# A change to a kernel

A Trainium2 kernel in raw Bass. Each change is traced through the code before it is run; then its result is given, and at the end why.

## The inputs

From the reference program:

~~~python
D_MODEL = 1024
BATCH = 1
SEQ = 512
DEPTH = 2
N_A_LAYERS = DEPTH // 2
N_B_LAYERS = DEPTH - N_A_LAYERS
D_FF = 2816
RMS_EPS = 1e-6
RWKV_HEAD_DIM = 64
RWKV_HEADS = D_MODEL // RWKV_HEAD_DIM
D_DECAY_LORA = 64
D_AAA_LORA = 64
D_MV_LORA = 32
D_GATE_LORA = 64
GN_EPS = 64e-5
DIL_GROUPS = ((128, 1), (512, 4), (2048, 16))
N_GROUPS = len(DIL_GROUPS)
ATTN_HEAD_DIM = 64
ATTN_HEADS = D_MODEL // ATTN_HEAD_DIM
Q_WIDTH = N_GROUPS * ATTN_HEADS * ATTN_HEAD_DIM
NEG_INF = -1e30
kernel_name = "rwkv7_yoco_dilated_macaron"
_drawn_inputs = setup_inputs
def setup_inputs(seed: int = 0) -> dict:
    key = jax.random.key(seed)
    ks = iter(jax.random.split(key, 40))
    f32 = jnp.float32
    D, F, NA, NB = D_MODEL, D_FF, N_A_LAYERS, N_B_LAYERS
    H, N = RWKV_HEADS, RWKV_HEAD_DIM
    def nrm(shape, scale):
        return jax.random.normal(next(ks), shape, f32) * scale
    def gain(shape):
        return 1.0 + nrm(shape, 0.02)
    def unif(shape, lo, hi):
        return jax.random.uniform(next(ks), shape, f32, lo, hi)
    return {
        "x": nrm((BATCH, SEQ, D), 1.0),
        "ffn_norm": gain((DEPTH, 2, D)),
        "ffn_w_in": nrm((DEPTH, 2, D, 2 * F), D ** -0.5),
        "ffn_w_out": nrm((DEPTH, 2, F, D), F ** -0.5),
        "mix_norm": gain((DEPTH, D)),
        "rwkv_mu": unif((NA, 6, D), 0.0, 1.0),
        "rwkv_w_rkv": nrm((NA, 3, D, D), D ** -0.5),
        "rwkv_w0": unif((NA, D), -5.0, -1.0),
        "rwkv_w1": nrm((NA, D, D_DECAY_LORA), D ** -0.5),
        "rwkv_w2": nrm((NA, D_DECAY_LORA, D), 0.1 * D_DECAY_LORA ** -0.5),
        "rwkv_a0": nrm((NA, D), 0.1),
        "rwkv_a1": nrm((NA, D, D_AAA_LORA), D ** -0.5),
        "rwkv_a2": nrm((NA, D_AAA_LORA, D), 0.5 * D_AAA_LORA ** -0.5),
        "rwkv_v0": 1.0 + nrm((NA - 1, D), 0.1),
        "rwkv_v1": nrm((NA - 1, D, D_MV_LORA), D ** -0.5),
        "rwkv_v2": nrm((NA - 1, D_MV_LORA, D), 0.5 * D_MV_LORA ** -0.5),
        "rwkv_g1": nrm((NA, D, D_GATE_LORA), D ** -0.5),
        "rwkv_g2": nrm((NA, D_GATE_LORA, D), D_GATE_LORA ** -0.5),
        "rwkv_k_k": 0.85 + nrm((NA, D), 0.05),
        "rwkv_k_a": 1.0 + nrm((NA, D), 0.05),
        "rwkv_r_k": nrm((NA, H, N), 0.1),
        "rwkv_ln_w": gain((NA, D)),
        "rwkv_ln_b": nrm((NA, D), 0.02),
        "rwkv_w_o": nrm((NA, D, D), D ** -0.5),
        "kv_norm": gain((D,)),
        "w_kv": nrm((D, 2 * Q_WIDTH), D ** -0.5),
        "k_norm": gain((N_GROUPS, ATTN_HEAD_DIM)),
        "attn_w_q": nrm((NB, D, Q_WIDTH), D ** -0.5),
        "q_norm": gain((NB, N_GROUPS, ATTN_HEAD_DIM)),
        "attn_w_o": nrm((NB, ATTN_HEADS * ATTN_HEAD_DIM, D), (ATTN_HEADS * ATTN_HEAD_DIM) ** -0.5),
    }
def setup_inputs(seed=0):
    import zlib
    import numpy as np
    out = dict(_drawn_inputs(seed))
    spreads = {}
    factors = {'ffn_norm': 3.323,
     'mix_norm': 2.884,
     'rwkv_w1': 8.0,
     'rwkv_w2': 8.0,
     'rwkv_k_k': 3.06,
     'rwkv_ln_w': 5.329,
     'rwkv_ln_b': 5.223,
     'kv_norm': 8.0,
     'k_norm': 8.0,
     'q_norm': 8.0}
    for name, (base, spread) in spreads.items():
        noise = np.random.default_rng([zlib.crc32(name.encode()), seed]).standard_normal(out[name].shape)
        drawn = base * np.exp(spread * noise) if base else spread * noise
        out[name] = __import__('jax').numpy.asarray(drawn.astype(out[name].dtype))
    for name, factor in factors.items():
        out[name] = (out[name] * factor).astype(out[name].dtype)
    return out
~~~

## The kernel

This version passes the check below. Parts that the changes do not touch are left out, as marked.

~~~python
from contextlib import ExitStack
import numpy as np
import concourse.bass as bass
from concourse import mybir
F32 = mybir.dt.float32
F32R = mybir.dt.float32r
ALU = mybir.AluOpType
ACT = mybir.ActivationFunctionType
AX = mybir.AxisListType
BF16 = mybir.dt.bfloat16
NEG = -1e30
P = 128
SLOTS = 4
LEAD = SLOTS - 1
CHUNK = 1024
KV_PHASE = 3
LEVELS = 6
ORDER = """
# ... lines 19 to 25 left out
    bs-1.0 state+0.1 lift+0.5 kk+2.0 inv-1.3 zs-2.5 decay-2.5 pend+0.0 ylo-1.0 gp-2.0 decay-2.6 zs-2.6
# ... lines 27 to 29 left out
EARLY = ("zwza", "tw", "ta", "dec", "undec", "pscan", "uscan", "pend", "tk", "kkp", "kk", "kka", "kp", "ara", "arr",
# ... lines 31 to 33 left out
def rwkv_steps(pairs, chunks):
    order = []
    for entry in ORDER.split():
        place, n = entry.split(".")
        at = max(place.find("+"), place.find("-"))
        order.append((place[:at], int(place[at:]), int(n)))
    steps = []
    for i in range(-3, pairs + 3):
        for kind, ahead, n in order:
# ... lines 43 to 45 left out
            elif q == pairs and kind in SPLIT_AT:
# ... lines 47 to 49 left out
    last = max(steps.index(("s", pairs - 1, chunks - 1)), steps.index(("gp", pairs - 2, 0)),
               steps.index(("ytp", pairs - 2, 0)))
# ... lines 52 to 56 left out
def build(nc, a, out, lo=0, upto=99):
    x_in = a["x"]
    _, T, D = x_in.shape
    KT = D // P
    FF = a["ffn_w_out"].shape[2]
    FT = FF // P
    TB = T // P
    EPS = 1e-6
    GROUPS = FT // 2
    G_CHUNKS = KT // 2
    FFN_CHUNKS = GROUPS * G_CHUNKS + FT
    assert T == 512 and D == 1024 and FT % 2 == 0 and GROUPS % 2 == 1 and (FT - 2) % SLOTS == 0
    ctx = ExitStack()
    with ctx:
        def sb(name, shape, dt=F32):
            return ctx.enter_context(nc.sbuf_tensor(name, shape, dt))
        def sem(name):
            return ctx.enter_context(nc.semaphore(name))
        GN_EPS = 64e-5
        psum = ctx.enter_context(nc.psum_tensor("bank", [P, 8, 512], F32))
        bank = [psum[:, i, :] for i in range(8)]
        def tensors(stack, **shapes):
            return [stack.enter_context(nc.sbuf_tensor(n, [P, *sh], dt)) for n, (sh, dt) in shapes.items()]
        CH, HD = 64, 64
        NC, UNITS = T // CH, 2 * TB
# ... lines 82 to 84 left out
        x, w_hi, ident, ones, par, stat, umask, lmask, ident2, head_ind = tensors(
            ctx, x=((KT, T), F32), w_hi=((SLOTS, CHUNK), F32R), ident=((P,), F32), ones=((P,), F32),
# ... lines 87 to 93 left out
        w_lo, square, ssq, rstd, diag = tensors(
            ctx, w_lo=((SLOTS, CHUNK), F32R), square=((2, T), F32), ssq=((T,), F32), rstd=((T,), F32),
            diag=((TB, P), F32))
        with ExitStack() as c:
            xg_hi, xg_lo, hid_hi, hid_lo, gate, up = tensors(
                c, xg_hi=((KT, T), F32R), xg_lo=((KT, T), F32R), hid_hi=((FT, T), F32R), hid_lo=((FT, T), F32R),
# ... lines 100 to 102 left out
        with ExitStack() as c:
# ... lines 104 to 107 left out
            with ExitStack() as c2:
                (tw, ta, dec, undec, resets, pcum, yt, ysq, ys, state, decayed, zs, cst, bs, units_k, ktok, inv_u, ln_w, bv,
                 _, ar, sel, ucum, kk, tk, pend) = tensors(
# ... lines 111 to 115 left out
                    sel=((KT, P), F32), ucum=((NC, CH + 1), F32), kk=((T,), F32), tk=((T,), F32), pend=((3, NC), F32))
# ... lines 117 to 122 left out
        NG = a["k_norm"].shape[0]
        HEADS = D // HD
        with ExitStack() as c:
# ... lines 126 to 130 left out
            with ExitStack() as c3:
                (spread_w,) = tensors(c3, spread_w=((2, 2, TB, 2, HD), F32))
# ... lines 133 to 156 left out
        for name in ("kv_norm", "rwkv_w0", "rwkv_a0", "rwkv_k_k", "rwkv_k_a", "rwkv_r_k", "rwkv_ln_w", "rwkv_ln_b"):
# ... lines 158 to 160 left out
            elif name != "kv_norm":
# ... lines 162 to 191 left out
        EVENTS = dict(
            exps=2, scan=4, kk=1, tk=1, kka=1, kp=1, ar=2, bk=2, pend=1, rk=1, bs=1,
# ... lines 194 to 196 left out
        S = {name: sem(f"rwkv_{name}") for name in EVENTS}
# ... lines 198 to 202 left out
        par_turned = sem("par_turned")
        par_ready = sem("par_ready")
        x_turned = sem("x_turned")
        id_zero = sem("id_zero")
        const_ready = sem("const_ready")
        w_landed = [[sem(f"w_landed{i}_{h}") for h in range(2)] for i in range(SLOTS)]
        w_hi_ready = sem("w_hi_ready")
        w_lo_ready = sem("w_lo_ready")
        w_used = sem("w_used")
        x_new = sem("x_new")
        sq_ready = sem("sq_ready")
        ssq_ready = sem("ssq_ready")
        xg_hi_ready = sem("xg_hi_ready")
        xg_lo_ready = sem("xg_lo_ready")
        ms_ready = sem("ms_ready")
        var_ready = sem("var_ready")
        inv_ready = sem("inv_ready")
        root_ready = sem("root_ready")
        diag_ready = sem("diag_ready")
        spread_done = sem("spread_done")
        rstd_ready = sem("rstd_ready")
        rstd_step = sem("rstd_step")
        squares_spread = sem("squares_spread")
        gate_scaled = sem("gate_scaled")
        up_scaled = sem("up_scaled")
        silu_done = sem("silu_done")
        hid_done = sem("hid_done")
        hid_hi_ready = sem("hid_hi_ready")
        hid_lo_ready = sem("hid_lo_ready")
        out_done = sem("out_done")
        y_turned = sem("y_turned")
        y_ready = sem("y_ready")
        y_right_ready = sem("y_right_ready")
        y_stored = sem("y_stored")
        stored = [sem(f"stored{i}") for i in range(2)]
        keys_landed = [[sem(f"keys_landed{i}_{g}") for g in range(3)] for i in range(2)]
        values_landed = [[sem(f"values_landed{i}_{g}") for g in range(3)] for i in range(2)]
        (staged_even, staged_odd, v_even, v_odd, group_normed, group_turned, group_squared, group_summed,
         group_inv, group_var, group_root, gains_ready, attn_mask_step, attn_const, negmax_ready,
         scores_done, p_ready, pv_done, converted, merged, exps_ready, weights_ready,
         w_spread, weighted, o_hi_ready, o_lo_ready, spread_source, picked_done) = [sem(n) for n in (
             "staged_even", "staged_odd", "v_even", "v_odd", "group_normed", "group_turned",
             "group_squared", "group_summed", "group_inv", "group_var", "group_root", "gains_ready", "attn_mask_step",
             "attn_const", "negmax_ready", "scores_done", "p_ready", "pv_done", "converted", "merged",
             "exps_ready", "weights_ready", "w_spread", "weighted", "o_hi_ready", "o_lo_ready", "spread_source", "picked_done")]
        u_copied = [sem(f"u_copied{f}") for f in range(2)]
        turn_done = [sem(f"turn_done{i}") for i in range(2)]
        turn_read = [sem(f"turn_read{i}") for i in range(2)]
        def plus(const, i, step):
            return const if i is None else i * step + const
        def load_chunk(sp, c, halves, i=None, step=0):
            s = c % SLOTS
            if i is not None or c >= SLOTS:
                sp.wait_ge(w_lo_ready, plus(c - SLOTS + 1, i, step))
            for h, (src, place) in enumerate(halves):
                sp.dma_start(place(w_raw[:, s, :]), src).then_inc(w_landed[s][h], 16)
# ... lines 259 to 264 left out
        def split_hi(act, c, i=None, step=0):
            s = c % SLOTS
            for h in range(2):
                act.wait_ge(w_landed[s][h], plus((c // SLOTS + 1) * 16, i, step * 16 // SLOTS))
            if i is not None or c >= SLOTS:
                act.wait_ge(w_used, plus(c - SLOTS + 1, i, step))
            act.activation(w_hi[:, s, :], w_raw[:, s, :], ACT.Copy).then_inc(w_hi_ready, 1)
        def split_lo(pool, c, i=None, step=0):
            s = c % SLOTS
            pool.wait_ge(w_hi_ready, plus(c + 1, i, step))
            pool.tensor_tensor(w_lo[:, s, :], w_raw[:, s, :], w_hi[:, s, :].bitcast(F32),
# ... lines 276 to 292 left out
        def products(pe, o, s, w0, x_hi, x_lo, start, stop):
            hi, lo = w_hi[:, s, w0:w0 + P], w_lo[:, s, w0:w0 + P]
            pe.matmul(o, hi, x_hi, start=start, stop=False)
            pe.matmul(o, hi, x_lo, start=False, stop=False)
            return pe.matmul(o, lo, x_hi, start=False, stop=stop)
        def products_turned(pe, o, s, w0, x_hi, x_lo, start, stop):
            hi, lo = w_hi[:, s, w0:w0 + 512], w_lo[:, s, w0:w0 + 512]
# ... lines 300 to 302 left out
        def place(ph, m):
            return ph["order"].index(m)
        def update_dve(dve, ph):
            u, p, st = ph["update"], ph["prep"], ph["stat"]
            def new_x(i):
                m = ph["order"][i]
                if u == 0:
                    dve.wait_ge(x_turned, i + 1)
                    dve.tensor_copy(x[:, m], bank[m][:, :]).then_inc(x_new, 1)
                    return
                if i == KT - 1:
                    dve.wait_ge(w_used, ph["c0"])
                elif ph["order"] == IN_ORDER:
                    dve.wait_ge(out_done, ph["outs"] + i + 1)
                elif i == 3:
                    dve.wait_ge(w_used, ph["c0"] - G_CHUNKS)
                else:
                    dve.wait_ge(out_done, ph["outs"] + i + 1 - i // 4)
                dve.scalar_tensor_tensor(x[:, m], bank[m][:, :], ph["scale"], x[:, m],
                                         ALU.mult, ALU.add).then_inc(x_new, 1)
            def low(i):
                m = ph["order"][i]
                dve.wait_ge(xg_hi_ready, KT * p + i + 1)
                dve.scalar_tensor_tensor(xg_lo[:, m], x[:, m], col(ph["gain"], m), xg_hi[:, m].bitcast(F32),
# ... lines 327 to 334 left out
            first, ahead = (0, 4) if ph["order"] == IN_ORDER else (4, 2)
            if u is not None:
                for i in range(first):
# ... lines 338 to 341 left out
                if first:
                    low(first - 1)
                    add_squares(first - 1)
                for i in range(first, first + ahead):
# ... lines 346 to 348 left out
            for i in range(first, KT):
                if p is not None:
                    low(i)
                if u is not None and i + ahead < KT:
                    new_x(i + ahead)
                if ph["ssq"] is not None:
                    add_squares(i)
        def update_act(act, ph, first=0, end=KT):
            u, p, st = ph["x"], ph["prep"], ph["stat"]
            for i in range(first, end):
                m = ph["order"][i]
                act.wait_ge(x_new, KT * u + i + 1)
                if ph["update"] is None:
                    act.wait_ge(w_used, ph["c0"] - QKV_CHUNKS + m // 2 + 1)
                if p is not None:
                    act.activation(xg_hi[:, m], x[:, m], ACT.Copy, scale=col(ph["gain"], m)).then_inc(xg_hi_ready, 1)
                if st is not None:
# ... lines 366 to 370 left out
        def columns(ph):
            return TB if ph is mix0 else 2 * TB
        def mean_square_pe(pe, ph, b):
            if b == 0:
                pe.wait_ge(ssq_ready, KT * (ph["ssq"] + 1))
                pe.wait_ge(x_new, KT * (ph["x"] + 1))
            ts = slice(b * P, (b + 1) * P) if b < TB else slice(b - TB, T, TB)
# ... lines 378 to 380 left out
        def spread_squares_pe(pe, ph):
            pe.wait_ge(ssq_ready, KT * (ph["ssq"] + 1))
            pe.wait_ge(x_new, KT * (ph["x"] + 1))
            if ph["cols"] is not None:
                pe.wait_ge(var_ready, ph["cols"] + 1)
            pe.matmul(bank[7][:, :], ones[:, :], ssq[:, :], start=True, stop=True).then_inc(squares_spread, 1)
        def rstd_dve(dve, ph):
            n = ph["rstd"]
# ... lines 389 to 391 left out
            dve.tensor_scalar(rstd[:, :], bank[7][:, :], 1.0 / D, EPS, ALU.mult, ALU.add).then_inc(rstd_step, 1)
            dve.wait_ge(rstd_step, 2 * n + 1)
            dve.reciprocal(rstd[:, :], rstd[:, :]).then_inc(rstd_step, 1)
        def rstd_act(act, ph):
            act.wait_ge(rstd_step, 2 * (ph["rstd"] + 1))
            act.activation(rstd[:, :], rstd[:, :], ACT.Sqrt).then_inc(rstd_ready, 1)
# ... lines 398 to 402 left out
        def columns_dve(dve, ph):
# ... lines 404 to 410 left out
            if ph is not mix0:
# ... lines 412 to 420 left out
        PAIRS = GROUPS // 2
        IN_ORDER = tuple(range(KT))
        STEP = 2 * G_CHUNKS
        def peeled(ph):
            return int(ph["nth"] == 0)
        def ffn_load(sp, ph):
# ... lines 427 to 429 left out
            def group(c, g, i=None, js=range(G_CHUNKS)):
                for j in js:
                    load_chunk(sp, c + j, column_halves([
                        w_in[:, 2 * j:2 * j + 2, h, bass.ds(g * 256, 256)] for h in range(2)]), i, STEP)
# ... lines 434 to 437 left out
            if ph["update"] is None:
                for gi in range(len(KV_GROUPS) - 2, len(KV_GROUPS)):
                    store_group(sp, plan[KV_PHASE - lo], gi)
            with sp.Fori(0, PAIRS) as i:
                for u in range(2):
                    group(c0 + G_CHUNKS * (u + 1), i * 2 + (u + 1), i)
            c1 = c0 + GROUPS * G_CHUNKS
# ... lines 445 to 449 left out
        def ffn_act(act, ph):
            n, c0 = ph["n"], ph["c0"]
            base = ph["nth"] * FT
            def silus(t, i=None):
                for f in range(2):
                    act.wait_ge(gate_scaled, plus(base + t + f + 1, i, 4))
                    act.activation(gate[:, f], gate[:, f], ACT.Silu).then_inc(silu_done, 1)
                for f in range(2):
                    act.wait_ge(hid_done, plus(base + t + f + 1, i, 4))
                    act.activation(hid_hi[:, bass.ds(plus(t + f, i, 4), 1), :], up[:, f:f + 1, :],
                                   ACT.Copy).then_inc(hid_hi_ready, 1)
            if ph["update"] is None:
                for i in range(2):
                    act.wait_ge(stored[i], 16 * (len(KV_GROUPS) // 2))
            def two_groups(i=None):
                for u in range(2):
                    for j in range(G_CHUNKS):
                        split_hi(act, c0 + SLOTS + G_CHUNKS * u + j, i, STEP)
# ... lines 468 to 472 left out
            for j in range(G_CHUNKS - 1):
                split_hi(act, c0 + SLOTS + STEP * PAIRS + j)
            silus(FT - 2)
            c1 = c0 + LEAD + GROUPS * G_CHUNKS
            split_hi_run(act, c1, min(FT, CHUNKS - c1))
        def ffn_dve(dve, ph):
            n, c0 = ph["n"], ph["c0"]
            base = ph["nth"] * FT
            def evacuate(t, half, i=None):
                dve.wait_ge(w_used, plus(c0 + G_CHUNKS * (t // 2 + 1), i, STEP))
                for f in range(2):
                    dve.tensor_tensor(gate[:, f], bank[4 * half + f][:, :], rstd[:, :],
                                      ALU.mult).then_inc(gate_scaled, 1)
                for f in range(2):
                    if i is not None or base + t > 0:
                        dve.wait_ge(hid_lo_ready, plus(base + t, i, 4))
                    dve.tensor_tensor(up[:, f], bank[4 * half + 2 + f][:, :], rstd[:, :],
                                      ALU.mult).then_inc(up_scaled, 1)
                for f in range(2):
                    dve.wait_ge(silu_done, plus(base + t + f + 1, i, 4))
                    dve.wait_ge(up_scaled, plus(base + t + f + 1, i, 4))
                    dve.tensor_tensor(up[:, f], gate[:, f], up[:, f], ALU.mult).then_inc(hid_done, 1)
                for f in range(2):
                    dve.wait_ge(hid_hi_ready, plus(base + t + f + 1, i, 4))
                    tile = bass.ds(plus(t + f, i, 4), 1)
                    dve.tensor_tensor(hid_lo[:, tile, :], up[:, f:f + 1, :], hid_hi[:, tile, :].bitcast(F32),
                                      ALU.subtract).then_inc(hid_lo_ready, 1)
            dve.wait_ge(rstd_ready, ph["rstd"] + ph["copied"] + 1)
            if peeled(ph):
                for u in range(2):
                    evacuate(2 * u, u)
            with dve.Fori(peeled(ph), PAIRS) as i:
                for u in range(2):
                    evacuate(2 * u, u, i)
            evacuate(FT - 2, 0)
        def ffn_pool(pool, ph):
            c = ph["c0"] + LEAD
            split_lo_run(pool, c, min(FFN_CHUNKS, CHUNKS - c))
        def ffn_pe(pe, ph):
            n, c0 = ph["n"], ph["c0"]
            base = ph["nth"] * FT
            if ph["update"] is None:
                pe.wait_ge(v_even, 2 * (KEYS_GROUPS - 1))
                pe.wait_ge(v_odd, 2 * (KEYS_GROUPS - 1))
            def group(c, g, half, i=None, first=False):
                for j in range(G_CHUNKS):
                    s = (c + j) % SLOTS
                    pe.wait_ge(w_lo_ready, plus(c + j + 1, i, STEP))
                    if j == 0 and g > 0 and (i is not None or base + g > 1):
                        pe.wait_ge(up_scaled, plus(base + 2 * (g - 1), i, 4))
                    for kk in range(2):
# ... lines 524 to 536 stand in the diff
            group(c0, 0, 0, first=True)
            if ph["update"] is None:
                pe.wait_ge(v_even, 2 * KEYS_GROUPS)
                pe.wait_ge(v_odd, 2 * KEYS_GROUPS)
            if peeled(ph):
                for u in range(2):
                    group(c0 + G_CHUNKS * (u + 1), u + 1, 1 - u)
            with pe.Fori(peeled(ph), PAIRS) as i:
                for u in range(2):
                    group(c0 + G_CHUNKS * (u + 1), u + 1, 1 - u, i)
            c1 = c0 + GROUPS * G_CHUNKS
            def rows(c, k, order, start=False, stop=False, i=None):
                s = c % SLOTS
                pe.wait_ge(w_lo_ready, plus(c + 1, i, SLOTS))
                tile = bass.ds(plus(k, i, SLOTS), 1)
                for m in order:
                    if start:
                        pe.wait_ge(up_scaled, base + FT - (2 if m >= 4 else 0))
                        pe.wait_ge(hid_lo_ready, base + FT - 2)
                    last = products(pe, bank[m][:, :], s, m * P, hid_hi[:, tile, :], hid_lo[:, tile, :],
                                    start, stop)
                    if stop and m < KT - 1:
                        last.then_inc(out_done, 1)
                last.then_inc(w_used, 1)
# ... lines 561 to 567 left out
        def start_load(sp, load_chunks):
# ... lines 569 to 571 left out
            for first, n, v in PAR_LOADS:
                sp.dma_start(par_rows[first % P:first % P + n * KT, first // P, :],
                             v.rearrange("(k p) -> k p", p=P)).then_inc(par_landed, 16)
            for i, v in enumerate((a["k_norm"], a["q_norm"][0])):
                row = PAR_QK - P + i * NG
                for half in range(2):
                    sp.dma_start(par_rows[row:row + NG, 1, half * HD:(half + 1) * HD], v).then_inc(par_landed, 16)
            load_chunks(range(1, G_CHUNKS))
# ... lines 580 to 585 left out
        def start_pe(pe):
# ... lines 587 to 594 left out
            pe.wait_ge(x_new, 2)
# ... lines 596 to 605 left out
        HD = 64
        PAIRS_H = D // P
        CH = 64
        NC = T // CH
# ... lines 610 to 642 left out
        def mix_hi_act(act, n, c0):
            s = n % RING
            act.wait_ge(mix_ready, n + 1)
            if n >= RING:
                act.wait_ge(w_used, c0 + n - RING + 1)
# ... lines 648 to 653 left out
        def lora_places(own):
            return ((MIX_W, lora_wa[:, 1 - own, :, 0:HD]), (MIX_A, lora_wa[:, 1 - own, :, HD:P]),
                    (MIX_G, lora_g[:, :, (1 - own) * HD:(2 - own) * HD]))
        def scale_lora_dve(dve):
            dve.wait_ge(lora_landed, 16 * 3)
            for _, own in lora_places(1):
                gain = par[:, PAR["mix0"]:PAR["mix0"] + KT]
                dve.tensor_tensor(own, own, gain.unsqueeze(2).to_broadcast([P, KT, HD]), ALU.mult).then_inc(rwkv_const, 1)
            dve.wait_ge(rwkv_const, 6 + 3)
            for (j, own), (_, shifted) in zip(lora_places(1), lora_places(0)):
                mu = par[:, PAR[f"mu{j}"]:PAR[f"mu{j}"] + KT]
                dve.tensor_tensor(shifted, own, mu.unsqueeze(2).to_broadcast([P, KT, HD]), ALU.mult
# ... lines 666 to 669 left out
        def before_rwkv_dve(dve, ph):
# ... lines 671 to 681 left out
            dve.wait_ge(w_used, ph["c0"] - FT)
# ... lines 683 to 686 left out
        def rwkv_load(sp, ph):
# ... lines 688 to 690 left out
            sp.wait_ge(w_used, c0 - FT)
            for (_, own), name in zip(lora_places(1), ("rwkv_w1", "rwkv_a1", "rwkv_g1")):
                sp.dma_start(own, a[name][0].rearrange("(k p) n -> p k n", p=P)).then_inc(lora_landed, 16)
            sp.wait_ge(x_new, KT * (ph["x"] + 1))
            sp.dma_start(lora2[0:HD, 0], a["rwkv_w2"][0]).then_inc(lora_landed, 16)
            sp.dma_start(lora2[HD:P, 0], a["rwkv_a2"][0]).then_inc(lora_landed, 16)
            sp.dma_start(lora2[HD:P, 1], a["rwkv_g2"][0]).then_inc(lora_landed, 16)
# ... lines 698 to 700 left out
            sp.wait_ge(w_used, c0 + 3 * KT)
            for hh in range(2):
                src = a["rwkv_ln_w"][0].rearrange("(q h d) -> h q d", h=2, d=HD)[hh].unsqueeze(0)
                sp.dma_start(ln_w[head(1 - hh)], src.to_broadcast([CH, KT, HD])).then_inc(lora_landed, 16)
# ... lines 705 to 707 left out
        inorms_padded = lora_u[0:HD, 1, :]
# ... lines 709 to 722 left out
        def rwkv_project_act(act, ph):
# ... lines 724 to 727 left out
            act.activation(rstd[:, :], bank[5][:, :], ACT.Copy).then_inc(rstd_ready, 1)
            mix_act(act, 0, c0)
            for t in range(MIX_TILES):
                if t + 1 < RING:
                    mix_act(act, t + 1, c0)
                elif t >= RING:
# ... lines 734 to 758 left out
        def value_halves(m, odd):
            rows = slice(odd * CH, (odd + 1) * CH)
            src = bank[m][rows, :].rearrange("p (q h d) -> p q h d", h=2, d=HD)
            res = []
            for hh in range(2):
                dst = slice((1 - hh) * CH, (2 - hh) * CH)
                res.append((v2[dst, m % 2 * 4:m % 2 * 4 + 4, 2 * (m // 2) + odd, :], src[:, :, hh, :]))
            return res
        def copy_values_act(act, c0):
            for m in range(8):
                if m < 7:
                    act.wait_ge(projected, 14 + m + 1)
                else:
                    act.wait_ge(w_used, c0 + 3 * KT)
                for dst, src in value_halves(m, 0):
                    act.activation(dst, src, ACT.Copy).then_inc(v_even_copied, 1)
        def copy_values_dve(dve, c0):
            for m in range(8):
                if m < 7:
                    dve.wait_ge(projected, 14 + m + 1)
                else:
                    dve.wait_ge(w_used, c0 + 3 * KT)
                for dst, src in value_halves(m, 1):
                    dve.tensor_copy(dst, src).then_inc(v_odd_copied, 1)
        def lora_act(act):
            act.wait_ge(lora_added, 1)
            act.activation(lora_u[0:HD, 0], lora_u[0:HD, 0], ACT.Tanh).then_inc(lora_ready, 1)
            act.wait_ge(lora_scaled, 3)
            act.activation(lora_u[HD:P, 1], k_sq[0:HD, 1], ACT.Copy).then_inc(lora_ready, 1)
            act.wait_ge(lora_added, 2)
            act.activation(lora_u[HD:P, 1], lora_u[HD:P, 1], ACT.Sigmoid).then_inc(lora_ready, 1)
        def lora_scale_dve(dve):
            for n, (dst, b) in enumerate(((lora_u[:, 0], 0), (k_sq[:, 0], 2), (k_sq[:, 1], 1))):
                dve.wait_ge(lora_summed, (1, 3, 2)[n])
                dve.tensor_tensor(dst, bank[b][:, :], rstd[:, :], ALU.mult).then_inc(lora_scaled, 1)
            dve.wait_ge(lora_scaled, 2)
            dve.tensor_tensor(lora_u[:, 0, 1:T], lora_u[:, 0, 1:T], k_sq[:, 0, 0:T - 1], ALU.add).then_inc(lora_added, 1)
        def lora_gate_dve(dve):
            dve.wait_ge(lora_ready, 2)
            dve.tensor_tensor(lora_u[HD:P, 1, 1:T], k_sq[HD:P, 1, 0:T - 1], lora_u[HD:P, 1, 1:T],
                              ALU.add).then_inc(lora_added, 1)
        def copy_projection(act, i, c0):
            for m in range(8):
                if m < 7:
                    act.wait_ge(projected, 7 * i + m + 1)
                else:
                    act.wait_ge(w_used, c0 + KT * (i + 1))
                act.activation((k_all, r_all)[i][:, m], bank[m][:, :], ACT.Copy).then_inc(projection_copied, 1)
        def rwkv_project_dve(dve, ph):
            dve.wait_ge(rwkv_const, RWKV_CONSTS)
            dve.wait_ge(spread_done, 1)
            for k in range(KT + 2):
                if k == 0:
                    dve.wait_ge(rstd_ready, 1 + 1)
                if k < KT:
                    dve.scalar_tensor_tensor(h[:, k, 1:T + 1], x[:, k], col(ph["h_gain"], k), rstd[:, :],
# ... lines 815 to 827 left out
            for n in range(RING, MIX_TILES):
                mix_dve(dve, n)
                mix_lo_dve(dve, n)
                if n == 2 * KT + LEAD:
                    for half in range(2):
                        pscan_dve(dve, 0, half)
                    dve.wait_ge(norm_summed, 1)
                    for half in range(2):
                        uscan_dve(dve, 0, half)
# ... lines 837 to 842 left out
        def rwkv_project_pe(pe, ph):
            c0 = ph["c0"]
            pe.wait_ge(rwkv_const, RWKV_CONSTS)
            for k in range(KT):
                for n, (b, w) in enumerate(((0, lora_wa[:, 0, k]), (1, lora_g[:, k]), (2, lora_wa[:, 1, k]))):
                    pe.wait_ge(x_new, KT * ph["x"] + (n if k == 0 else k) + 1)
# ... lines 849 to 856 left out
            def row(i, k, ms):
# ... lines 858 to 861 left out
                for m in ms:
# ... lines 863 to 865 left out
                    elif k == 0:
                        pe.wait_ge(projection_copied, 8 * (i - 1) + m + 1)
                    if i < 2:
                        last = products(pe, bank[m][:, :], s, m * P, mix_hi[:, slot], mix_lo[:, slot], k == 0, k == KT - 1)
# ... lines 870 to 876 left out
            for i in range(2):
                for k in range(KT):
                    row(i, k, FIRST_BANKS if i == k == 0 else range(8)).then_inc(w_used, 1)
# ... lines 880 to 890 left out
            after_read(pe, 0, "kk")
            for k in range(3):
                row(2, k, (0,)).then_inc(w_used, 1)
            for k in range(3, KT):
                row(2, k, range(8)).then_inc(w_used, 1)
        steps = rwkv_steps(PAIRS_H, NC)
        WORK = dict(zwza=["zw", "za"], kkp=["kk"], bsp=["bs"], un=["ub", "uk"], tu=["btok", "ktok"], ba=["ba0", "ba1"],
                    flip=["flip"], ytp=["yt"], gp=["gate"])
        work_order = [(0, "zw"), (0, "za"), (0, "kk")]
# ... lines 900 to 914 left out
        READS = dict(act=dict(tw=["zw"], ta=["za"], bs=["bs"], btok=["btok"], ktok=["ktok"], baa=["ba0"], ys=["yt"],
                              inv=["flip"]),
                     dve=dict(kk=["kk"], amb=["ub"], amk=["uk"], bad=["ba1"], yg=["gate"]))
        read_at = {(0, "zw"): ("act", 1), (0, "za"): ("act", 2), (0, "kk"): ("dve", 1)}
# ... lines 919 to 940 left out
        def need(eng, name, q, n=None):
            per = EVENTS[name]
            if q >= 0 and per * q + (per if n is None else n) > 0:
                eng.wait_ge(S[name], per * q + (per if n is None else n))
        def done(ins, name):
            ins.then_inc(S[name], 1)
        def head(hh):
            return slice(hh * CH, (hh + 1) * CH)
# ... lines 949 to 966 left out
        def zwza_pe(pe, q, _):
            work_free(pe, q, "zw")
            work_free(pe, q, "za")
            pe.matmul(work_bank(q, "zw")[:, :], lora2[0:HD, 0, q * P:(q + 1) * P], lora_u[0:HD, 0],
                      start=True, stop=True).then_inc(work_done, 1)
            pe.matmul(work_bank(q, "za")[:, :], lora2[HD:P, 0, q * P:(q + 1) * P], lora_u[HD:P, 0],
# ... lines 973 to 989 left out
        def half_scan(dve, out, factors, n):
            part = slice(n * NC // 2, (n + 1) * NC // 2)
            done(dve.tensor_tensor_scan(flat(out[:, part, :]), flat(factors[:, part, :]), flat(resets[:, part, :]),
# ... lines 993 to 1011 left out
        def kkp_pe(pe, q, _):
# ... lines 1013 to 1015 left out
            work_free(pe, q, "kk")
            pe.matmul(work_bank(q, "kk")[:, :], sel[0:HD, q, :], inorms_padded,
                      start=True, stop=True).then_inc(work_done, 1)
        def kk_dve(dve, q, _):
            work_full(dve, q, "kk")
            need(dve, "kka", q - 1)
            need(dve, "ar", q - 1, 1)
            ins = dve.scalar_tensor_tensor(kk[:, :], k_all[:, q], col("rwkv_k_k", q), work_bank(q, "kk")[:, :],
                                           ALU.mult, ALU.mult)
            read_work(ins, q, "kk")
        def kka_dve(dve, q, _):
            after_read(dve, q, "kk")
            after_read(dve, q, "za")
            need(dve, "tk", q)
            done(dve.scalar_tensor_tensor(ta[:, :], ta[:, :], 1.0, kk[:, :], ALU.add, ALU.mult), "kka")
        def kp_pool(pool, q, _):
            need(pool, "tk", q)
            after_read(pool, q, "kk")
            done(pool.tensor_tensor(k_all[:, q], k_all[:, q], tk[:, :], ALU.mult), "kp")
        def ara_dve(dve, q, _):
            need(dve, "scan", q, 2)
            after_read(dve, q, "kk")
            need(dve, "y", q - 3)
            done(dve.scalar_tensor_tensor(ar[:, 2 - q % 3, :, 0, :], pcum[:, :, 0:CH], -2.0, chunks(kk[:, :]),
# ... lines 1040 to 1113 left out
        def lift_pe(pe, q, l):
# ... lines 1115 to 1120 left out
            elif l == 1:
# ... lines 1122 to 1124 left out
            for cc in range(4):
                for v in range(2):
                    for hh in range(2):
                        c = 4 * v + cc
                        cols = slice(cc * 32, (cc + 1) * 32)
# ... lines 1130 to 1226 left out
        def z_values(pe, q, c):
            for hh in range(2):
                last = pe.matmul(bank[6][rows_of(c, hh), c * CH:(c + 1) * CH], am_k(q)[head(1 - hh), c, 0:CH],
                                 v2[head(1 - hh), q, c, :], start=c == 0, stop=True, skip_group_check=True)
# ... lines 1231 to 1236 left out
        def key_values(pe, q, c):
            for hh in range(2):
                last = pe.matmul(bank[7][head(hh), c * CH:(c + 1) * CH], ktok[head(1 - hh), q % 2, c, :],
                                 v2[head(1 - hh), q, c, :], start=c == 0, stop=True, skip_group_check=True)
# ... lines 1241 to 1263 left out
        def z_pe(pe, q, c):
# ... lines 1265 to 1268 left out
            for hh in range(2):
                last = pe.matmul(bank[6][rows_of(c, hh), c * CH:(c + 1) * CH], ar[head(hh), 2 - q % 3, c, 0, :],
                                 state[head(hh), c % 2, :], start=False, stop=True, skip_group_check=True)
# ... lines 1272 to 1288 left out
        def s_pe(pe, q, c):
# ... lines 1290 to 1295 left out
            if c < NC - 1:
                for hh in range(2):
                    rows = rows_of(c, hh)
                    last = pe.matmul(bank[7][head(hh), c * CH:(c + 1) * CH], am_b(q)[rows, c, 2 * CH:3 * CH],
                                     zs[rows, c % 2, :], start=False, stop=True, skip_group_check=True)
# ... lines 1301 to 1327 left out
        def ycen_dve(dve, q, _):
            need(dve, "gn", q, 1)
            done(dve.scalar_tensor_tensor(chunks(yt[:, :]), cst[:, 0, :].unsqueeze(2).to_broadcast([P, NC, CH]), -1.0 / HD,
# ... lines 1331 to 1335 left out
        def yvar_dve(dve, q, _):
# ... lines 1337 to 1339 left out
            done(dve.tensor_scalar(cst[:, 2, :], cst[:, 1, :], 1.0 / HD, GN_EPS, ALU.mult, ALU.add), "gn")
# ... lines 1341 to 1386 left out
        def gp_pe(pe, q, _):
            work_free(pe, q, "gate")
            pe.matmul(work_bank(q, "gate")[:, :], lora2[HD:P, 1, q * P:(q + 1) * P], lora_u[HD:P, 1],
# ... lines 1390 to 1413 left out
        STEP_DVE = dict(pscan=pscan_dve, uscan=uscan_dve, kk=kk_dve, kka=kka_dve, ara=ara_dve,
# ... lines 1415 to 1448 left out
        def pool_select(pool, ph):
            pool.wait_ge(norm_summed, 1)
            pool.memset(sel[0:HD, :, :], 0.0).then_inc(sel_ready, 1)
            pool.wait_ge(sel_ready, 2)
            m = sel[0:HD, :, :].rearrange("p q (h d) -> p q h d", h=2)
            pool.affine_select(out=m, in_=m, compare_op=ALU.not_equal, fill=0.5, base=0,
                               pattern=[[-2, KT], [-1, 2], [0, HD]], channel_multiplier=1).then_inc(sel_ready, 1)
            pool.wait_ge(sel_ready, 3)
        def rwkv_act(act, ph):
            rwkv_project_act(act, ph)
            for kind, q, n in steps:
                if kind == "wohi":
                    split_hi(act, ph["c0"] + 3 * KT + n)
                elif kind in STEP_ACT:
                    STEP_ACT[kind](act, q, n)
            split_hi_run(act, ph["c0"] + 3 * KT + SLOTS, min(KT - 1, CHUNKS - ph["c0"] - 3 * KT - SLOTS))
        def rwkv_dve(dve, ph):
            rwkv_project_dve(dve, ph)
            copy_values_dve(dve, ph["c0"])
            dve.wait_ge(w_used, ph["c0"] + 3 * KT)
# ... lines 1469 to 1471 left out
        def rwkv_pool(pool, ph):
# ... lines 1473 to 1482 left out
            for kind, q, n in steps:
# ... lines 1484 to 1487 left out
                elif kind in STEP_POOL:
# ... lines 1489 to 1491 left out
        def rwkv_pe(pe, ph):
# ... lines 1493 to 1497 left out
            def wo_rows(k, ms):
                pe.wait_ge(w_lo_ready, c0 + k + 1)
                need(pe, "y_lo", k)
                for m in ms:
# ... lines 1502 to 1505 left out
                    last = products(pe, bank[m][:, :], (c0 + k) % SLOTS, m * P, y_hi[:, k], y_lo[:, k],
# ... lines 1507 to 1510 left out
            for kind, q, n in steps:
# ... lines 1512 to 1514 left out
                elif kind in STEP_PE:
# ... lines 1516 to 1519 left out
            for k in range(SLOTS):
                wo_rows(k, late).then_inc(w_used, 1)
            for k in range(SLOTS, KT):
                wo_rows(k, range(KT)).then_inc(w_used, 1)
        COLS = 512
# ... lines 1525 to 1537 left out
        def qkv_source(kind, g, hf, j):
            w, first = (a["attn_w_q"][0], 0) if kind == "q" else (a["w_kv"], 0 if kind == "k" else NG * D)
            first += g * D + hf * COLS
            return [(w[(2 * j + kk) * P:(2 * j + kk + 1) * P, first:first + COLS],
                     lambda slot, kk=kk: slot[:, kk * COLS:(kk + 1) * COLS]) for kk in range(2)]
        def qkv_load(sp, ph):
            n_v = 0
            for gi, grp in enumerate(ph["groups"]):
                for j in range(QKV_CHUNKS):
                    load_chunk(sp, ph["c0"] + gi * QKV_CHUNKS + j, qkv_source(*grp, j))
                if ph["groups"] is Q_GROUPS and gi == 2:
# ... lines 1549 to 1554 left out
        def store_group(sp, ph, gi):
# ... lines 1556 to 1562 left out
            elif kind == "v":
# ... lines 1564 to 1570 left out
        def regroup_act(act, ph, gi, j):
            if gi != first_regrouped(ph) - 1:
                return
            act.wait_ge(w_used, ph["c0"] + gi * QKV_CHUNKS + j + 1)
            for k in (2 * j, 2 * j + 1):
                act.activation(regrouped(xg_hi[:, k]), strided(x[:, k]), ACT.Copy,
                               scale=col(ph["gain"], k)).then_inc(xg_hi_ready, 1)
        def regroup_dve(dve, ph, gi):
            if gi != first_regrouped(ph) - 1:
                return
            for k in range(KT):
                dve.wait_ge(xg_hi_ready, KT * ph["prep2"] + k + 1)
                dve.scalar_tensor_tensor(regrouped(xg_lo[:, k]), strided(x[:, k]), col(ph["gain"], k),
                                         regrouped(xg_hi[:, k].bitcast(F32)), ALU.mult, ALU.subtract).then_inc(xg_lo_ready, 1)
# ... lines 1585 to 1601 left out
        def qkv_pe(pe, ph):
            for gi, grp in enumerate(ph["groups"]):
                for j in range(QKV_CHUNKS):
                    c = ph["c0"] + gi * QKV_CHUNKS + j
                    pe.wait_ge(w_lo_ready, c + 1)
                    for kk in range(2):
# ... lines 1608 to 1612 left out
                        for b in range(TB):
                            if k == 0:
                                if gi == 0:
                                    pe.wait_ge(x_new, KT * ph["x"] + b + 1)
                                banks_free(pe, ph, gi, b)
                                if gi == 1 and b == TB - 1:
                                    pe.wait_ge(var_ready, ph["cols"] + 1)
                                    if ph["groups"] is KV_GROUPS:
                                        pe.wait_ge(rstd_step, 2 * ph["rstd"] + 1)
# ... lines 1622 to 1626 left out
                    last.then_inc(w_used, 1)
# ... lines 1628 to 1638 left out
        def qkv_act(act, ph):
            act.wait_ge(root_ready, ph["cols"] + 1)
            for gi, (kind, g, hf) in enumerate(ph["groups"]):
# ... lines 1642 to 1651 left out
                act.wait_ge(w_used, end)
# ... lines 1653 to 1684 left out
        def qkv_dve(dve, ph):
# ... lines 1686 to 1690 left out
            for gi, (kind, g, hf) in enumerate(ph["groups"]):
# ... lines 1692 to 1695 left out
                if kind == "v":
                    dve.wait_ge(w_used, end)
# ... lines 1698 to 1738 left out
        def qkv_pool(pool, ph):
# ... lines 1740 to 1745 left out
            pool.wait_ge(x_new, KT * (ph["x"] + 1))
# ... lines 1747 to 1754 left out
        UNITS_A = [(q, f, half) for q in range(PAIRS_H) for f in range(2) for half in range(2)]
# ... lines 1756 to 1796 left out
        def attn_load(sp, ph):
# ... lines 1798 to 1800 left out
            sp.wait_ge(w_used, ph["c0"] + len(Q_GROUPS) * QKV_CHUNKS)
# ... lines 1802 to 1810 left out
        def load_wo(sp, ph, j):
            k, first = j % SLOTS * 2, 0 if j >= SLOTS else COLS
            load_chunk(sp, ph["c0"] + len(Q_GROUPS) * QKV_CHUNKS + j, [
                (a["attn_w_o"][0, (k + kk) * P:(k + kk + 1) * P, first:first + COLS],
                 lambda slot, kk=kk: slot[:, kk * COLS:(kk + 1) * COLS]) for kk in range(2)])
        def score_bank(i, hh):
            return bank[2 * (i % 2) + hh]
        def scores_pe(pe, i):
            q, f, half = UNITS_A[i]
# ... lines 1820 to 1850 left out
        def pv_pe(pe, i):
            q, f, half = UNITS_A[i]
# ... lines 1853 to 1928 left out
        def attn_pe(pe, ph):
# ... lines 1930 to 1948 left out
            def wo_row(j, kk, k, m0):
# ... lines 1950 to 1955 left out
                if kk == 1:
                    last.then_inc(w_used, 1)
# ... lines 1958 to 1971 left out
        def exps_act(act, i):
            q, f, half = UNITS_A[i]
# ... lines 1974 to 1983 left out
        def attn_act(act, ph):
# ... lines 1985 to 1997 left out
            def spread(q):
# ... lines 1999 to 2002 left out
                for f in range(2):
                    act.activation(spread_w[:, q % 2, f], joint[:, 1 + f, :, 2 * q:2 * q + 2].unsqueeze(3).to_broadcast(
                        [P, TB, 2, HD]), ACT.Copy).then_inc(spread_source, 1)
# ... lines 2006 to 2022 left out
        def negmax_dve(dve, i):
            q, f, half = UNITS_A[i]
# ... lines 2025 to 2029 left out
        def attn_dve(dve, ph):
            qkv_dve(dve, ph)
            for i in range(1, NU + 2):
# ... lines 2033 to 2040 left out
                if i >= 2:
                    q, f, half = UNITS_A[i - 2]
# ... lines 2043 to 2080 left out
        def end_pe(pe, ph):
            for m in range(KT):
                pe.wait_ge(x_new, KT * ph["x"] + m + 1)
# ... lines 2084 to 2119 left out
        c, u, p, st, ssqs, cols, rstds, outs, ffns, before = 0, 0, 0, 0, 0, 0, 0, 0, 0, None
        for ph in plan:
# ... lines 2122 to 2214 left out
~~~

## The check

Each version is built for the chip and then run in the instruction-level simulator with its race detector on. The run must end, and the outputs must be finite and agree with the reference within bounds. A version can fail by a data race, a semaphore race, a deadlock, NaN or inf, wrong values, a read of memory that it has not written, or a refusal by the build. The simulator fills memory that was never written with NaN and refuses most reads of bytes that still belong to an earlier tile.

## Change 1, to the kernel above

~~~diff
--- before.py
+++ after.py
@@ -524,13 +524,18 @@
                         k = 2 * j + kk
                         if first:
                             pe.wait_ge(xg_lo_ready, KT * ph["prep"] + place(ph, k) + 1)
-                        for m in range(4):
-                            if first and k == 0:
-                                pe.wait_ge(x_new, KT * ph["x"] + place(ph, m) + 1)
-                            if half == 1 and k == 0 and m == 3:
-                                pe.wait_ge(rstd_step, 2 * ph["rstd"] + 1)
-                            last = products(pe, bank[4 * half + m][:, :], s, kk * 512 + m * P,
-                                            xg_hi[:, k], xg_lo[:, k], k == 0, k == KT - 1)
+                        for i_m in range(4):
+                            for m in (i_m, (i_m + 2) % 4):
+                                if first and k == 0:
+                                    pe.wait_ge(x_new, KT * ph["x"] + place(ph, m) + 1)
+                                if half == 1 and k == 0 and m == 3:
+                                    pe.wait_ge(rstd_step, 2 * ph["rstd"] + 1)
+                            for w, h in ((w_hi, xg_hi), (w_hi, xg_lo), (w_lo, xg_hi)):
+                                for part, m in ((slice(0, HD), i_m), (slice(HD, P), (i_m + 2) % 4)):
+                                    w0 = kk * 512 + m * P
+                                    last = pe.matmul(bank[4 * half + m][:, :], w[part, s, w0:w0 + P], h[part, k],
+                                                     start=k == 0 and i_m < 2 and w is w_hi and h is xg_hi,
+                                                     stop=k == KT - 1 and i_m >= 2 and w is w_lo, skip_group_check=True)
                         if first and ph["stat"] is not None and j == 2 and kk == 0:
                             spread_squares_pe(pe, ph)
                     last.then_inc(w_used, 1)
~~~

### Trace

**Step 1, hunk by hunk.** There is one hunk, inside `group` of `ffn_pe`.
- `for m in range(4)` becomes `for i_m in range(4)`, which handles two banks per trip: `i_m` and `(i_m + 2) % 4`.
- The `x_new` and `rstd_step` waits are now taken for both banks before either is written.
- `products` (three matmuls over 128 rows) becomes six matmuls over 64 rows. Rows 0-63 go to bank `4*half + i_m` and rows 64-127 to bank `4*half + (i_m+2)%4`.
- `start` and `stop` depend on `k`, `i_m`, `w` and `h`, and `skip_group_check=True` is added.
- Buffers touched: `w_hi`, `w_lo`, `xg_hi`, `xg_lo`, PSUM banks 0-7. `w_used` still hangs on `last`. No allocation changes.

**Step 2, is every product formed once?** For one `k`, the order of (rows, m) is as follows.
- i_m=0: (low, 0), (high, 2).
- i_m=1: (low, 1), (high, 3).
- i_m=2: (low, 2), (high, 0).
- i_m=3: (low, 3), (high, 1).

Each pair runs three times, for hi·hi, hi·lo and lo·hi, the same three terms as `products`. Every bank therefore gets both halves of all three terms. `w0 = kk * 512 + m * P` is computed from the `m` of its own pair, so bank 2 at i_m=0 reads weight columns 256-383 (kk=0), as it should. `w[part, s, ...]` and `h[part, k]` use the same partitions: [64,128] stationary, [64,512] moving. The largest column is 512+384+128 = 1024 = `CHUNK`, in bounds.

**Step 3, do the start flags clear a partial sum?** `start` needs k=0, i_m<2, `w is w_hi` and `h is xg_hi`.
- At i_m=0, bank 0 (low) and bank 2 (high) each start on their first matmul.
- At i_m=1, banks 1 and 3 do.
- At i_m=2 and 3 all four banks are revisited with `start` false, so they add.

The PSUM page of the Trainium skill says a first-matmul flag clears the bits of the whole bank over the written quadrants. Here M=128, so all four quadrants of only that bank are cleared, once per group. The high half starting banks 2 and 3 does no harm, since it is their first write. Middle `k`, say 3: no start, all accumulate. At k=7, `stop` falls on the `w_lo` matmul at i_m 2 and 3: banks 2 and 0, then 3 and 1, each on its final write. The flags are consistent.

**Step 4, are the bank-free waits still ahead of the writes?** With `first` and k=0, trip i_m=0 waits `x_new` for places of 0 and 2, then writes banks 0 and 2. Trip 1 waits for 1 and 3 and writes those. Trips 2 and 3 repeat waits already met. For `half == 1`, bank 7 is m=3, first written at i_m=1 by the high rows. The wait loop there visits m in (1, 3), so `pe.wait_ge(rstd_step, 2 * ph["rstd"] + 1)` precedes the write. The `up_scaled` wait at j=0 is above the loop and covers every bank of the half: for g=3 it asks for base+4, after both gate and both up reads of group 1, which used the same half. No write moved ahead of its guard.

**Step 5, could an earlier wait deadlock?** Bank 2's `x_new` wait now comes before bank 1's matmuls. The DVE's `new_x` waits on `x_turned`, `out_done` or `w_used` up to `ph["c0"]`, all raised by PE before this group. Between the old and the new wait positions PE raises no semaphore: `w_used` comes only after both kk. The `rstd_step` producer needs `spread_squares_pe`, issued, where `ph["stat"]` is not None, in group 0 at j=2, while the wait is in group 1 or later. No cycle closes.

**Step 6, do two row tiles collide in one PSUM bank?** The PSUM page warns that TensorE writes from different row tiles into the same bank and quadrant at the same time collide. Neighbouring matmuls alternate rows 0-63 and 64-127, so they can overlap. Their banks differ by two in every trip.

Across trips, number the six matmuls per trip from 0. Bank 0's last low write is number 4, and its first high write is number 13. Between them the high row group must stream numbers 5, 7, 9 and 11, each 512 columns. Bank 2's last high write is number 5 and its first low write is 12, with low numbers 6, 8 and 10 in between.

From k to k+1: bank 0's last high write is 17 and its next low write is 24, with low numbers 18, 20 and 22 between. Bank 1: high 23, then low 30, with low 24, 26, 28 between. The TensorE page states that matmuls start and end in program order, and one row group streams its own matmuls in turn. So an overlap in one bank would need several full matmuls to vanish. The rotation keeps them apart, though by spacing and not by a semaphore; a detector demanding an explicit edge would object.

**Step 7, correction to that doubt.** The printed unchanged code has a related pattern. `z_values` feeds `rows_of(c, hh)` of bank 6 from `head(1 - hh)`, and `z_pe` later adds to the same rows from `head(hh)`. That crosses row tiles in one bank. Whatever waits stand between them are left out, so this softens the doubt without closing it.

**Step 8, does `last` cover all twelve earlier operands?** The final matmul of a chunk is high rows, bank 1, `w_lo`. The TensorE page calls a single increment on the last tile's matmul sound, because matmuls complete in program order. So `w_used` still means that slot `s` is read and the banks are written, for `split_hi` and for `evacuate`.

**Step 9, is the operand form legal?** Start partitions are 0 and 64, and the output covers 128 partitions of one bank, 512 fp32. `zwza_pe` already issues 64-row, 128-column matmuls at rows 0 and 64. Its dtype is not printed, so F32R at a half-height row tile has no printed precedent. The Trainium skill mentions float32r forcing the column group, which M=128 satisfies, and states no row limit.

**Step 10, names and neighbours.** `HD` is 64 in `build`. `h` and `w` become locals of `group`, and no printed line there needs the outer `h`. `spread_squares_pe` follows with a full-height matmul on bank 7 while half 0 uses banks 0-3, so there is no conflict.

**Step 11, weighing.** Arithmetic, flags, waits and completion hold. The riskiest access is the high-row write into bank 0 after the low-row write, closed by `(i_m + 2) % 4`, which puts whole matmuls of the same row group between. Residual risks are a strict row-tile detector and an F32R row-tile rule. The forecast is a pass.

Verdict before the run: it passes the check (chance of passing: 71 in 100).

### Result

The version failed with a data race.

~~~text
PsumBankConflict: PSUM bank conflict (core 0): PE WRITE(bank) and the earlier PE WRITE(bank) both use PSUM bank 2, partitions 0-31, and nothing orders them: the earlier instruction is PE instruction #40 and engine PE is only synchronized with PE instructions through #34. PSUM collision: two Tensor Engine matmuls from different row tiles (stationary operands at SBUF partitions 64 and 0, tiling mode 64x128) write the same PSUM bank quadrant (partitions 0-127 and 0-127) without ordering. The PE array runs different row tiles of one tiling mode concurrently; on trn2 this is NRT error 1004 (PSUM_COLLISION) at 4 or more fp32 columns per matmul and silently wrong sums at 1-2 columns.
Prior Instruction I-7723 :  PE Matmult out=[dt.float32@bank_set+1024:[[4096, 128], [1, 512]]] in=[dt.float32r@xg_hi_set+262144:[[4096, 64], [1, 512]], dt.float32r@w_lo_set+262400:[[4096, 64], [1, 128]]] start_tensor_calc=False stop_tensor_calc=False tile_size=(64, 128) tile_position=(64, 0) 
Current Instruction I-7734 :  PE Matmult wait:S[x_new]>=1 out=[dt.float32@bank_set+1024:[[4096, 128], [1, 512]]] in=[dt.float32r@xg_hi_set:[[4096, 64], [1, 512]], dt.float32r@w_hi_set+256:[[4096, 64], [1, 128]]] start_tensor_calc=False stop_tensor_calc=False tile_size=(64, 128) tile_position=(0, 0) 
~~~

## Trying a fix

Step 6 found it. I-7723 is trip 0's high-row `w_lo` write into bank 2, I-7734 trip 2's low-row `w_hi` write; PE is synchronized only through #34. A repair needs a completion wait or an explicit drain at each row-tile handover, while alternating the trip order by `k` removes the handover between consecutive `k`.

~~~diff
--- before.py
+++ after.py
@@ -202,4 +202,5 @@
         x_landed = [sem(f"x_landed{b}") for b in range(TB)]
         par_turned = sem("par_turned")
+        rows_swapped = sem("rows_swapped")
         par_ready = sem("par_ready")
         x_turned = sem("x_turned")
@@ -525,5 +526,9 @@
                         if first:
                             pe.wait_ge(xg_lo_ready, KT * ph["prep"] + place(ph, k) + 1)
-                        for i_m in range(4):
+                        for trip in range(4):
+                            i_m = (trip + 2 * k) % 4
+                            if trip == 2:
+                                last.then_inc(rows_swapped, 1)
+                                pe.wait_ge(rows_swapped, plus(KT * (ph["nth"] * GROUPS + g) + k + 1, i, 2 * KT))
                             for m in (i_m, (i_m + 2) % 4):
                                 if first and k == 0:
@@ -536,5 +541,5 @@
                                     last = pe.matmul(bank[4 * half + m][:, :], w[part, s, w0:w0 + P], h[part, k],
                                                      start=k == 0 and i_m < 2 and w is w_hi and h is xg_hi,
-                                                     stop=k == KT - 1 and i_m >= 2 and w is w_lo, skip_group_check=True)
+                                                     stop=k == KT - 1 and i_m < 2 and w is w_lo, skip_group_check=True)
                         if first and ph["stat"] is not None and j == 2 and kk == 0:
                             spread_squares_pe(pe, ph)
~~~

Each `k` raises `rows_swapped` once, on the last matmul before the handover, and waits for it. Consecutive `k` keep each bank on one row tile across their border, and a group returns to its banks only after the `up_scaled` chain. The count is `KT` per group, 2*`KT` per loop trip, and no other engine is involved. Remaining risks are one more semaphore, more register-held wait values in the loop, and a left-out user of these banks. Chance of passing: 84 in 100.

The patched version passed the check.

The pass confirms that one completion edge between a chunk row's second and third trips satisfies the row-tile rule, with the order alternated by `k` and the `stop` test moved to match. It cures the fault and keeps the split whole. It gives up overlap across that handover, and trip 2 also waits for trip 1, whose banks it does not touch. The patched version was not run on a chip.

## Why change 1 failed

By the PSUM page and the message, TensorE writes from different row tiles of one tiling mode into one bank and quadrant need synchronization; queue order is not enough. Before the change, `products` read all 128 rows as a single row tile, so queue order protected its accumulation.

On a chip the effect of the failing version is unclear: a real overlap raises 1004, but six matmuls lie between the pair.

The trace in hindsight. Step 6 had the pair, numbers 5 and 12 on bank 2, and recited the rule, then let it go: "The rotation keeps them apart, though by spacing and not by a semaphore". It assumed that in-order start and end, plus three low-row matmuls between, stands in for an ordering. Listing the waits inside the `i_m` loop would have shown only `x_new` and `rstd_step`, raised on DVE, and no increment by PE inside that loop. The patched version adds such an increment, `rows_swapped`, and a wait for it.

Step 7 softened the doubt with `z_values` and `z_pe`, whose waits are not printed, so it proved nothing. Step 11 repeats step 6's error: it calls the bank 0 pair "closed by `(i_m + 2) % 4`", which only sets the spacing. Its "Arithmetic, flags, waits and completion hold" is wrong on the waits, because the wait between the row tiles was missing. Step 8's "all twelve earlier operands" is a miscount: a chunk now has 48 matmuls. Step 9's F32R doubt did not come true, since the message shows 64-row float32r matmuls built and issued.

To carry over. When matmuls from different row tiles of one tiling mode write the same quadrant of one PSUM bank, as after a split of the contraction rows, look for a wait, direct or through another engine, or an explicit drain, that orders the later write after the earlier one's completion; alternating banks and in-order matmuls supply spacing, not the required synchronization.
